# A change to a kernel

A Trainium2 kernel in raw Bass. Each change is traced through the code before it is run; then its result is given, and at the end why.

## The inputs

From the reference program:

~~~python
D_MODEL = 1024
BATCH = 1
SEQ = 512
DEPTH = 1
DEC_BATCH = 8
DEC_SEQ = 8
PAST_LEN = 4096
PAGE_SIZE = 128
N_META = 16
D_MIX = D_MODEL
N_HEADS_DN = 4
DK = 128
DV = 128
DK_TOT = N_HEADS_DN * DK
DV_TOT = N_HEADS_DN * DV
QKV_DIM = 2 * DK_TOT + DV_TOT
SHORT_CONV = 4
CHUNK = 64
C_CONV = D_MIX - DV_TOT
CONV_WIDTH = 31
D_FF = 2816
D_IN = QKV_DIM + DV_TOT + 2 * N_HEADS_DN + 2 * C_CONV
EPS = 1e-6
kernel_name = 'hybrid_gdn_conformer_conv_decoder_step'
_drawn_inputs = setup_inputs
def setup_inputs(seed: int = 0) -> dict:
    key = jax.random.key(seed)
    ks = jax.random.split(key, 25)
    f32 = jnp.float32
    nrm = lambda i, shape, scale: jax.random.normal(ks[i], shape, f32) * scale
    gain = lambda i, shape: 1.0 + 0.05 * jax.random.normal(ks[i], shape, f32)
    a_log = jnp.log(jax.random.uniform(ks[13], (DEPTH, N_HEADS_DN), f32, 1.0, 16.0))
    dt = jnp.exp(jax.random.uniform(ks[14], (DEPTH, N_HEADS_DN), f32, math.log(1e-3), math.log(1e-1)))
    dt_bias = dt + jnp.log(-jnp.expm1(-dt))
    return {
        'x_prompt': nrm(0, (BATCH, SEQ, D_MODEL), 1.0),
        'x_sample': nrm(1, (DEC_BATCH, DEC_SEQ, D_MODEL), 1.0),
        'state_delta': nrm(2, (DEPTH, DEC_BATCH, N_HEADS_DN, DK, DV), 0.5),
        'state_qkv_conv': nrm(3, (DEPTH, DEC_BATCH, SHORT_CONV - 1, QKV_DIM), 1.0),
        'state_conv': nrm(4, (DEPTH, DEC_BATCH, CONV_WIDTH - 1, C_CONV), 1.0),
        'meta_tokens': nrm(5, (N_META, D_MODEL), 1.0),
        'ffn1_norm': gain(6, (DEPTH, D_MODEL)),
        'ffn1_w1': nrm(7, (DEPTH, D_MODEL, D_FF), D_MODEL ** -0.5),
        'ffn1_w3': nrm(8, (DEPTH, D_MODEL, D_FF), D_MODEL ** -0.5),
        'ffn1_w2': nrm(9, (DEPTH, D_FF, D_MODEL), D_FF ** -0.5),
        'mix_norm': gain(10, (DEPTH, D_MODEL)),
        'w_in': nrm(11, (DEPTH, D_MODEL, D_IN), D_MODEL ** -0.5),
        'qkv_conv_w': nrm(12, (DEPTH, SHORT_CONV, QKV_DIM), SHORT_CONV ** -0.5),
        'a_log': a_log,
        'dt_bias': dt_bias,
        'o_norm': gain(15, (DEPTH, DV)),
        'conv_w': nrm(16, (DEPTH, CONV_WIDTH, C_CONV), CONV_WIDTH ** -0.5),
        'conv_b': nrm(17, (DEPTH, C_CONV), 0.02),
        'conv_norm': gain(18, (DEPTH, C_CONV)),
        'w_out': nrm(19, (DEPTH, D_MIX, D_MODEL), D_MIX ** -0.5),
        'ffn2_norm': gain(20, (DEPTH, D_MODEL)),
        'ffn2_w1': nrm(21, (DEPTH, D_MODEL, D_FF), D_MODEL ** -0.5),
        'ffn2_w3': nrm(22, (DEPTH, D_MODEL, D_FF), D_MODEL ** -0.5),
        'ffn2_w2': nrm(23, (DEPTH, D_FF, D_MODEL), D_FF ** -0.5),
        'final_norm': gain(24, (D_MODEL,)),
    }
def setup_inputs(seed=0):
    import zlib
    import numpy as np
    out = dict(_drawn_inputs(seed))
    spreads = {}
    factors = {'o_norm': 3.228, 'conv_b': 4.252, 'conv_norm': 2.72, 'ffn2_norm': 3.381}
    for name, (base, spread) in spreads.items():
        noise = np.random.default_rng([zlib.crc32(name.encode()), seed]).standard_normal(out[name].shape)
        drawn = base * np.exp(spread * noise) if base else spread * noise
        out[name] = __import__('jax').numpy.asarray(drawn.astype(out[name].dtype))
    for name, factor in factors.items():
        out[name] = (out[name] * factor).astype(out[name].dtype)
    return out
~~~

## The kernel

This version passes the check below. Parts that the changes do not touch are left out, as marked.

~~~python
from contextlib import ExitStack
import numpy as np
import concourse.bass as bass
from concourse import mybir
F32 = mybir.dt.float32
F32R = mybir.dt.float32r
ACT = mybir.ActivationFunctionType
ALU = mybir.AluOpType
P = 128
D = 1024
KT = D // P
SEQ_LEN, N_META = 512, 16
# ... lines 13 to 18 stand in the diff
    return (TOK - lo) // 2
FT = 2816 // P
PARTS = [8, 8, 6]
H = 4
NQ = 3 * H
NC_ = 4
SC, CW = 4, 31
EPS = 1e-6
U_FFN1 = 0
FFN_UNITS = 2 * FT + 8 * len(PARTS)
U_GLU = U_FFN1 + FFN_UNITS
U_QKV = U_GLU + 2 * NC_
U_Z = U_QKV + NQ
U_OUT = U_Z + H
U_FFN2 = U_OUT + 8
U_END = U_FFN2 + FFN_UNITS
assert all(u % 4 == 0 for u in (U_FFN1, U_GLU, U_QKV, U_Z, U_OUT, U_FFN2, U_END))
QP = SC - 1 + L
QS = SC - 1 + LB
QE = QP + NB * QS
QO = QE - (SC - 1)
QW = -(-QE // 8) * 8
CP = CW - 1 + L
# ... lines 42 to 44 left out
MAIN = N_META + NB * LB
TILES = [(0, MAIN)] + [(MAIN + 128 * t, 128) for t in range(4)]
NT = len(TILES)
# ... lines 48 to 57 left out
def delta_schedule():
    chain = [[("start", t, i) for i in range(2)]
             + [(part, t, (l, q)) for l in range(1, LEVELS[t]) for part in ("low", "up", "flip")
                for q in range(2) if part != "flip" or l < LEVELS[t] - 1]
             + [("end", t, 0)] for t in range(NT)]
    streams = {
        "p": [("prep", t, i) for t in (0, 2, 4) for i in range(7)],
        "q": [("prep", t, i) for t in (1, 3) for i in range(7)],
        "t": [("tok", t, i) for t in range(NT) for i in range(2)],
        "a": chain[0] + chain[2] + chain[4],
        "b": chain[1] + chain[3],
        "s": [("scan", t, i) for t in range(1, NT) for i in range(7)],
        "f": [("first", 0, i) for i in range(11)],
        "z": [("silu", i, 0) for i in range(H + NC_)],
        "c": [("cast", c, 0) for c in range(NC_)],
# ... lines 73 to 81 left out
for _n, _w in (("ffn1_norm", 8), ("mix_norm", 8), ("ffn2_norm", 8), ("final_norm", 8), ("qkv_conv_w", NQ * SC),
               ("conv_w", NC_ * CW), ("conv_b", NC_), ("conv_norm", NC_), ("o_norm", 1), ("dt_bias", H),
               ("a_log", H), ("w_ba", KT * 2 * H)):
# ... lines 85 to 93 left out
NM = _at
# ... lines 95 to 135 left out
for _n, _w in (("fwd_p", P), ("fwd_s", CS * S_SEQ), ("back_a_p", P_OUT), ("back_b_p", P_OUT), ("back_a_s", LB * S_SEQ),
               ("back_b_s", LB * S_SEQ), ("tap_a_p", P), ("tap_b_p", P), ("tap_a_s", CS * S_SEQ),
               ("tap_b_s", CS * S_SEQ), ("conv_w", NC_ * P)):
# ... lines 139 to 153 left out
def build(nc, weights, x_t, vecs, masks, dfts, hist_q, hist_c, states, y_t, new_state, last_q, last_c):
    ctx = ExitStack()
    with ctx:
        def sb(name, shape, dt=F32, where=ctx):
            return where.enter_context(nc.sbuf_tensor(name, shape, dt))
        def sem(name):
            return ctx.enter_context(nc.semaphore(name))
        h = sb("h", [P, KT, TOK])
        raw = sb("raw", [P, 2, KT, P])
        rstd = sb("rstd", [P, TOK])
        ssum = sb("ssum", [P, TOK])
        sq = sb("sq", [P, 2, TOK])
        overlay = ExitStack()
        sb("work_head", [P, 4, QW], F32, overlay)
        xoc_lo = sb("xoc_lo", [P, NC_, QW], F32R, overlay)
        overlay.close()
        work = sb("work", [P, 8, QW])
        vec = sb("vec", [P, NV])
        mask = sb("mask", [P, NM])
        mean_d = sb("mean_d", [P, P])
        mean_c = sb("mean_c", [P, P])
        ones = sb("ones", [P, P])
        eps = sb("eps", [P, 1])
        overlay = ExitStack()
        xoc_hi = sb("xoc_hi", [P, NC_, TOK], F32R, overlay)
        overlay.close()
# ... lines 180 to 187 stand in the diff
        gcs = sb("gcs", [P, 2 * NT * H + H * NG])
        f_cum, f_rest, f_all, f_kbg = [sb("f_" + n, [P, NT, H]) for n in ("cum", "rest", "all", "kbg")]
        f_group = sb("f_group", [P, H * NG])
        gx = sb("gx", [P, H, NG])
        zone = ExitStack()
        w_hi = sb("w_hi", [P, 4, KT, P], F32R, zone)
        w_lo = sb("w_lo", [P, 4, KT, P], F32R, zone)
        x_hi = sb("x_hi", [P, KT, TOK], F32R, zone)
        x_lo = sb("x_lo", [P, KT, TOK], F32R, zone)
        zone.close()
        zone = ExitStack()
        def ring(name, n):
# ... lines 200 to 215 left out
        g_hi = sb("g_hi", [P, 8, TOK], F32R, zone2)
        g_lo = sb("g_lo", [P, 8, TOK], F32R, zone2)
        tap_spec = {kind + part: sb(f"tap_spec_{kind}{part}", [P, NC_ * P], F32, zone2) for kind in "ps" for part in "ab"}
        dft = sb("dft", [P, NDFT], F32, zone2)
        zone2.close()
        qo = sb("qo", [P, H, TOK], F32, zone2)
        overlay = ExitStack()
        xoh_hi = sb("xoh_hi", [P, H, TOK], F32R, overlay)
        xoh_lo = sb("xoh_lo", [P, H, TOK], F32R, overlay)
        overlay.close()
        kv = sb("kv", [P, 2 * H, TOK], F32, zone2)
        S = sb("S", [P, H, NG, P], F32, zone2)
        z = sb("z", [P, H, TOK], F32, zone2)
        ctx.enter_context(zone2)
        ps = ctx.enter_context(nc.psum_tensor("ps", [P, 4, 2, 512], F32))
        def bank(j):
            return ps[:, j // 2, j % 2, :]
        def heads(j, n):
            return bank(j).rearrange("p (h c) -> p h c", h=H)[:, :, 0:n]
        def v(name, i=0, n=1):
            return vec[:, VEC[name].start + i:VEC[name].start + i + n]
        def m(name, n=P, i=0):
            a = MASK[name].start + i * P
            return mask[0:n, a:a + n]
# ... lines 240 to 242 left out
        def inverse(t):
            return XY[t % 2][0:TILES[t][1], 1]
# ... lines 245 to 255 left out
        def by_channel(ap):
            return ap.rearrange("p (c n) -> p c n", c=NC_)
        window = sq[:, 0, 0:NC_ * P]
        spec_a, spec_b = ssum[:, 0:NC_ * P], sq[:, 1, 0:NC_ * P]
        def tile_mask(name, t, i=0, cols=None):
            n = TILES[t][1]
            a = MASK[name + "4" if t == 0 and name in ("incl", "strict") else name].start + i * P
            return mask[0:n, a:a + (cols or n)]
        def h4(ap, n):
            return ap[:, 0:H * n].rearrange("p (h c) -> p h c", h=H)
        n0 = MAIN
        VX = [work[0:n0, 0:2, :].rearrange("p a b -> p (a b)")[:, 0:NB * P],
              sq[0:n0].rearrange("p a b -> p (a b)")[:, 0:NB * P]]
# ... lines 269 to 278 left out
        unit_done = sem("unit_done")
        psum_free = sem("psum_free")
# ... lines 281 to 283 left out
        rstd_ready = sem("rstd_ready")
        x_hi_ready = sem("x_hi_ready"); x_ready = sem("x_ready")
        silu_done = sem("silu_done"); sr_ready = sem("sr_ready")
        g_hi_ready = sem("g_hi_ready"); g_ready = sem("g_ready")
        wba_hi_ready = sem("wba_hi_ready"); wba_ready = sem("wba_ready")
# ... lines 289 to 291 left out
        ab_ready = sem("ab_ready"); ba_ps = sem("ba_ps"); ba_scaled = sem("ba_scaled"); ba_tok_ps = sem("ba_tok_ps"); gate_act = sem("gate_act"); gates_ready = sem("gates_ready")
        sig_ready = sem("sig_ready"); c_in_ready = sem("c_in_ready")
# ... lines 294 to 305 left out
        for n in ("x_ready", "y_ready", "x_ps", "t1_ps", "t1_ready", "p_ps"):
# ... lines 307 to 318 left out
        def square_place(k, lo=0, stage=0):
            k = k % 6 if stage == 2 else k
            return sq[:, k, lo:] if k < 2 else work[:, k - 2, lo:TOK]
        def tail_cols(half):
            return slice(LATE + half * half_of(LATE), LATE + (half + 1) * half_of(LATE))
        def both(slot, lo=0):
            return ps[:, slot, :, 0:half_of(lo)]
        def two(ap):
            return ap.rearrange("p (a b) -> p a b", a=2)
        @block.sync
        def _(sp):
# ... lines 330 to 353 left out
            sp.dma_start(mask[:], masks).then_inc(hist_in, 16)
# ... lines 355 to 358 left out
            for c in range(NC_):
# ... lines 360 to 362 left out
            with sp.Fori(0, (U_QKV + 4 - 18) // 2) as i:
                load_pair(2 * i + 18)
            with sp.Fori(0, (U_OUT + 2 - U_QKV - 4) // 2) as i:
                load_pair(2 * i + U_QKV + 4)
            sp.wait_ge(conv_ps, NBLK)
            sp.wait_ge(unit_done, U_GLU)
            sp.dma_start(S[:, :, 1:NG, :], states).then_inc(state_in, 16)
            sp.wait_ge(c_in_ready, NC_)
            for c in range(NC_):
# ... lines 372 to 385 left out
            sp.wait_ge(c_stored, 16 * 2 * NC_)
        @block.tensor
        def _(pe):
            def first_pair():
                for k in range(KT):
                    pe.wait_ge(x_ready, k + 1)
                    for u in range(2):
                        for j, (k0, k1) in enumerate(W_PIECES):
                            if k == k0 and j < 2:
                                pe.wait_ge(piece_lo, 2 * j + u + 1)
                            elif k == k0:
                                pe.wait_ge(w_lo_ready, u + 1)
                        for n, (w, x) in enumerate(((w_hi, x_hi), (w_hi, x_lo), (w_lo, x_hi))):
                            for half in range(2):
                                last = nc.tensor.matmul(ps[:, u, half, 0:HALF], w[:, u, k, :],
                                                        x[:, k, half * HALF:(half + 1) * HALF],
                                                        start=(k == 0 and n == 0), stop=(k == KT - 1 and n == 2),
                                                        skip_group_check=True)
                        if k == KT - 1:
                            last.then_inc(unit_done, 1)
            def product(u, slot, kt, xh, xl, k_sem=None, k_base=0, lo=0, out=None, halfway=None):
                w_half = half_of(lo)
                pe.wait_ge(w_lo_ready, u + 1)
                for k in range(kt):
                    if halfway is not None and k == kt // 2:
                        halfway()
                    if k_sem is not None:
                        pe.wait_ge(k_sem, k_base + k + 1)
                    for n, (w, x) in enumerate(((w_hi, xh), (w_hi, xl), (w_lo, xh))):
                        for half in range(2):
                            a = lo + half * w_half
                            last = nc.tensor.matmul(ps[:, slot if out is None else out, half, 0:w_half], w[:, slot, k, :],
                                                    x[:, k, a:a + w_half],
                                                    start=(k == 0 and n == 0), stop=(k == kt - 1 and n == 2),
                                                    skip_group_check=halfway is not None)
                last.then_inc(unit_done, 1)
            def mean_square(stage, u, lo=0):
                w_half = half_of(lo)
                pe.wait_ge(ssum_step, 8 * (stage + 1))
                if u:
                    pe.wait_ge(psum_free, u)
                for half in range(2):
                    a = lo + half * w_half
                    last = nc.tensor.matmul(ps[:, 3, half, 0:w_half], mean_d[:], ssum[:, a:a + w_half],
                                            start=True, stop=True)
                return last
            def ffn(stage, base, g0, k_base, lo=0):
                for p, (u0, n, g) in enumerate(parts(base, g0)):
                    if p == 0:
                        if stage == 0:
                            first_pair()
                            product(u0 + 2, 2, KT, x_hi, x_lo,
                                    halfway=lambda: mean_square(0, 0).then_inc(stats_done, 1))
                            pe.wait_ge(rstd_ready, 1)
                            product(u0 + 3, 3, KT, x_hi, x_lo)
                        for j in range(4 if stage else 0):
                            u = u0 + j
                            if j == 3:
                                pe.wait_ge(rstd_ready, stage + 1)
                            elif stage:
                                pe.wait_ge(psum_free, u0 - 1)
                            product(u, j, KT, x_hi, x_lo, x_ready if j == 0 else None, k_base, lo)
                            if j == 1:
                                mean_square(stage, u0, lo).then_inc(stats_done, 1)
                    with pe.Fori(1 if p == 0 else 0, n // 2) as i:
                        for j in range(4):
                            pe.wait_ge(psum_free, 4 * i + (u0 + j - 3))
                            product(4 * i + (u0 + j), j, KT, x_hi, x_lo, lo=lo)
                    d0 = u0 + 2 * n
                    if d0 + 8 == U_END:
                        for j in range(7):
                            pe.wait_ge(psum_free, d0 + j - 3)
                            product(d0 + j, j % 4, n, g_hi, g_lo, g_ready if j == 0 else None, g, lo)
                        continue
                    with pe.Fori(0, 2) as i:
                        for j in range(4):
                            pe.wait_ge(psum_free, 4 * i + (d0 + j - 3))
                            product(4 * i + (d0 + j), j, n, g_hi, g_lo, g_ready if j == 0 else None, g, lo)
            pe.wait_ge(ones_set, 1)
            ffn(0, U_FFN1, 0, 0)
            for j in range(4):
                u = U_GLU + j
                if j == 3:
# ... lines 469 to 491 stand in the diff
            def mm(out, lhsT, rhs, start=True, stop=True):
                return nc.tensor.matmul(out, lhsT, rhs, start=start, stop=stop, skip_group_check=True)
            ident = m("ident")
            def tap_transforms():
                pe.wait_ge(dft_in, 16)
                pe.wait_ge(psum_free, U_QKV)
                for q, (kind, part) in enumerate((k, a) for k in "ps" for a in "ab"):
                    n = BLOCKS[0 if kind == "p" else -2][2]
                    last = mm(bank(4 + q)[0:n, :], d(f"tap_{part}_{kind}", CW), d("conv_w", CW))
                last.then_inc(taps_ps, 1)
            def window_in(b):
                kind, at, rows, out, cols = BLOCKS[b]
                if b == 0:
                    pe.wait_ge(c_in_ready, NC_)
                    pe.wait_ge(taps_ready, 4)
                else:
                    pe.wait_ge(win_ready, b)
                for c in range(NC_):
# ... lines 510 to 518 left out
            def window_out(b):
# ... lines 520 to 524 left out
                for c in range(NC_):
# ... lines 526 to 538 left out
            def gate_sums():
                pe.wait_ge(s["gx_ready"], 1)
                for t, (c0, n) in enumerate(TILES):
                    g = gate["g"][0:n, t, :]
                    mm(bank(7)[:, H * t:H * (t + 1)], tile_mask("incl", t, cols=P), g)
                    mm(bank(7)[:, H * (NT + t):H * (NT + t + 1)], ones[:] if t else mask[0:n, MASK["same4"]], g)
                mm(bank(7)[:, 2 * NT * H:2 * NT * H + H * NG], ones[0:n0, :],
                   gx[0:n0].rearrange("p h g -> p (h g)")).then_inc(s["gsum_ps"], 1)
            def norm_sums(t, b0, b1):
                n = TILES[t][1]
# ... lines 549 to 555 left out
            def conv_means():
                pe.wait_ge(s["diffs"], 1)
                pe.wait_ge(csq_sum, NC_ - 1)
                for half in range(2):
                    last = mm(ps[:, 3, half, 0:HALF], mean_c[:], ssum[:, half * HALF:(half + 1) * HALF])
                last.then_inc(cn_ps, 1)
            for i in range(NQ + H):
                u = U_QKV + i
                pe.wait_ge(psum_free, u - 3 if i < 2 else u - 1)
                product(u, u % 4, KT, x_hi, x_lo, out=u % 2)
# ... lines 566 to 576 left out
            def prep(t, i):
                c0, n = TILES[t]
                cols = slice(c0, c0 + n)
                b0, b1 = side_banks(t)
                if i == 1:
                    if t < 2:
                        pe.wait_ge(psum_free, U_OUT - 1 + t)
                    elif t == 2 or t == 4:
# ... lines 585 to 599 left out
            def tok(t, i):
                if i:
                    return
                c0, n = TILES[t]
                cols = slice(c0, c0 + n)
# ... lines 605 to 617 left out
            def start(t, i):
                c0, n = TILES[t]
                cols = slice(c0, c0 + n)
                p, a, b, base = chain_at(t)
                if i == 0:
# ... lines 623 to 626 left out
                    elif t == 2:
# ... lines 628 to 633 left out
                else:
                    pe.wait_ge(s["y_first"][p], t // 2 + 1)
                    for q in range(2):
                        if q == 1:
                            if t < 2:
                                pe.wait_ge(s["att_ready"], t + 1)
                            elif t == 2:
# ... lines 641 to 650 left out
            def low(t, lq):
# ... lines 652 to 654 left out
                pe.wait_ge(s["x_ready"][p][q], base + l)
# ... lines 656 to 718 left out
            def out_half(j, k0, k1):
                if j == 0 and k0 == 4:
                    pe.wait_ge(w_lo_ready, U_OUT + 1)
                    pe.wait_ge(s["u_ready"], 3)
                    pe.wait_ge(xoc_ready, NC_)
# ... lines 724 to 793 left out
            for u in range(8):
# ... lines 795 to 800 left out
                if u >= 4:
                    pe.wait_ge(psum_free, U_OUT + u - 3)
                pe.wait_ge(w_lo_ready, U_OUT + u + 1)
                for k in list(range(4, 8) if u >= 2 else ()) + list(range(4)):
                    if u == 0 and k == 0:
                        pe.wait_ge(xoh_ready, NT)
                    xh, xl, kk = (xoh_hi, xoh_lo, k) if k < 4 else (xoc_hi, xoc_lo, k - 4)
                    for r, (w, x) in enumerate(((w_hi, xh), (w_hi, xl), (w_lo, xh))):
                        for half in range(2):
                            a = LATE + half * w_half
                            last = nc.tensor.matmul(ps[:, OUT_SLOT[j], half, 0:w_half], w[:, j, k, :], x[:, kk, a:a + w_half],
                                                    start=(u >= 2 and k == 4 and r == 0), stop=(k == 3 and r == 2),
                                                    skip_group_check=True)
                last.then_inc(unit_done, 1)
            ffn(2, U_FFN2, FT, 16, LATE)
            def last_unit(half, k0, k1):
                n, w_half = PARTS[-1], half_of(LATE)
                a = LATE + half * w_half
                for k in range(k0, k1):
                    for r, (w, x) in enumerate(((w_hi, g_hi), (w_hi, g_lo), (w_lo, g_hi))):
                        last = nc.tensor.matmul(ps[:, 3, half, 0:w_half], w[:, 3, k, :], x[:, k, a:a + w_half],
                                                start=(k == 0 and r == 0), stop=(k == n - 1 and r == 2),
                                                skip_group_check=True)
                return last
            def tail_mean(half, squares, start):
                w_half = half_of(LATE)
                a = LATE + half * w_half
                return nc.tensor.matmul(ps[:, 0, half, 0:w_half], mean_d[:], squares[:, a:a + w_half], start=start,
                                        stop=not start, skip_group_check=True)
            pe.wait_ge(psum_free, U_END - 4)
# ... lines 831 to 834 left out
            pe.wait_ge(psum_free, U_END - 3)
# ... lines 836 to 843 left out
        def _(act):
            def split_hi(u, slot, first=False):
                if not isinstance(u, int):
                    act.wait_ge(raw_in[slot % 2], u * 8 + (16 - 8 * (slot % 2)))
                else:
                    act.wait_ge(raw_in[slot % 2], 16 * (u // 2 + 1))
                if not first:
                    act.wait_ge(unit_done, u - 3)
                nc.scalar.copy(w_hi[:, slot], raw[:, slot % 2]).then_inc(w_hi_ready, 1)
            def prepare(stage, norm, ready, split=True, lo=0):
                for k in range(KT if stage < 3 else KT - 1):
# ... lines 855 to 860 left out
                    if split:
                        nc.scalar.activation(x_hi[:, k, lo:], h[:, k, lo:], ACT.Copy, scale=v(norm, k)).then_inc(x_hi_ready, 1)
            def root(stage, slot=3, lo=0):
                nc.scalar.preload_act_table_set("natural_log_exp_and_others")
                act.wait_ge(stats_done, stage + 1)
                nc.scalar.activation(two(rstd[:, lo:]), both(slot, lo), ACT.Ln, bias=eps[:]).then_inc(log_done, 1)
                act.wait_ge(log_done, stage + 1)
                nc.scalar.activation(rstd[:, lo:], rstd[:, lo:], ACT.Exp, scale=-0.5).then_inc(rstd_ready, 1)
            def hidden(ua, f, gslot, j, lo):
                act.wait_ge(psum_free, ua + 1)
                nc.scalar.activation(work[:, 2 + j, lo:TOK], work[:, j, lo:TOK], ACT.Silu).then_inc(silu_done, 1)
                split_hi(ua + 4, (2 * j) % 4)
                act.wait_ge(psum_free, ua + 2)
                nc.scalar.copy(g_hi[:, gslot, lo:], work[:, 6 + j, lo:TOK]).then_inc(g_hi_ready, 1)
                split_hi(ua + 5, (2 * j + 1) % 4)
            def ffn(base, g0, finish, lo=0):
                for p, (u0, n, g) in enumerate(parts(base, g0)):
# ... lines 878 to 881 left out
                    if p < len(PARTS) - 1:
                        with act.Fori(0, 2) as i:
                            for j in range(4):
                                split_hi(4 * i + (d0 + j + 4), j)
# ... lines 886 to 889 left out
            def hi_piece(u, j):
                k0, k1 = W_PIECES[j]
                act.wait_ge(piece_in[j] if j < 2 else raw_in[u], 16)
                nc.scalar.copy(w_hi[:, u, k0:k1], raw[:, u, k0:k1]).then_inc(piece_hi if j < 2 else w_hi_ready, 1)
            def x_cast(k):
                for q, (k0, k1) in enumerate(X_PIECES):
                    if k == k0:
                        act.wait_ge(x_in[q], 16)
                nc.scalar.activation(x_hi[:, k], h[:, k], ACT.Copy, scale=v("ffn1_norm", k)).then_inc(x_hi_ready, 1)
# ... lines 899 to 905 left out
            x_cast(3)
            hi_piece(0, 2)
            hi_piece(1, 2)
            for k in range(4, KT):
                x_cast(k)
                x_square(k - 4)
            split_hi(2, 2, True)
            x_square(4)
            x_square(5)
            split_hi(3, 3, True)
            x_square(6)
            x_square(7)
# ... lines 918 to 924 stand in the diff
                    def ready(k):
                        if d0 + k + 4 < U_END:
                            split_hi(d0 + k + 4, k % 4)
                        if k == 0 and stage == 3:
                            nc.scalar.preload_act_table_set("natural_log_exp_and_others")
                        act.wait_ge(psum_free, d0 + k + 1)
                    prepare(stage, norm, ready, norm is not None, lo)
                return finish
            ffn(U_FFN1, 0, finish_with(1, "mix_norm"))
            root(1)
            act.wait_ge(pads_set, 1)
            act.wait_ge(hist_in, 16 * (2 + NC_))
# ... lines 937 to 952 stand in the diff
                    for q, (kind, part) in enumerate((k, a) for k in "ps" for a in "ab"):
                        n = BLOCKS[0 if kind == "p" else -2][2]
                        nc.scalar.copy(tap_spec[kind + part][0:n], bank(4 + q)[0:n, :]).then_inc(taps_ready, 1)
                if 1 <= i < 1 + NBLK:
                    b = i - 1
                    rows = BLOCKS[b][2]
                    act.wait_ge(win_ps, b + 1)
                    if b:
                        act.wait_ge(spec_ps, b)
                    nc.scalar.copy(window[0:rows], bank(4)[0:rows, :]).then_inc(win_ready, 1)
                if 3 <= i < 3 + NBLK:
                    b = i - 3
                    out, cols = BLOCKS[b][3:]
                    act.wait_ge(conv_ps, b + 1)
                    y = bank(6)[:, 0:NC_ * P_OUT].rearrange("p (c n) -> p c n", c=NC_)
                    skip = 0
                    if b == 0:
                        skip = N_META
                        nc.scalar.copy(work[:, 4:8, 0:skip], y[:, :, 0:skip])
                    nc.scalar.copy(work[:, 4:8, out + skip:out + cols], y[:, :, skip:cols]).then_inc(conv_ready, 1)
            for i in range(NQ):
                u = U_QKV + i
                split_hi(u + 4, (u + 4) % 4)
                between(i)
                act.wait_ge(psum_free, u + 1)
                e = work[:, i % 2, :]
                nc.scalar.copy(lastq[:, i, 0:3], e[:, L:L + 3])
                nc.scalar.copy(lastq[:, i, 3:27].rearrange("p (b w) -> p b w", b=NB),
# ... lines 981 to 985 left out
                nc.scalar.activation(q[:, MAIN:TOK], a[:, N_META:L], ACT.Silu)
# ... lines 987 to 990 left out
            def gate_factors():
                act.wait_ge(s["diffs"], 1)
                nt = NT * H
# ... lines 994 to 997 left out
            def norm_squares(t):
                c0, n = TILES[t]
                cols = slice(c0, c0 + n)
# ... lines 1001 to 1007 left out
            def norm_factors(t, b0, b1):
                n = TILES[t][1]
                p = t % 2
                act.wait_ge(s["norms_ps"], t + 1)
                for q, b in enumerate((b0, b1)):
# ... lines 1013 to 1017 left out
            def conv_squares(c):
                if c == 3:
                    act.wait_ge(csq_sum, 1)
                nc.scalar.activation(sq[:, (c - 1) % 2, :] if c else ssum[:], work[:, 4 + c, 0:TOK], ACT.Square,
# ... lines 1022 to 1037 left out
            nc.scalar.activation(two(ssum[:]), ps[:, 3, :, 0:HALF], ACT.Ln, bias=eps[:]).then_inc(c_factor, 1)
# ... lines 1039 to 1042 left out
            def prep(t, i):
                c0, n = TILES[t]
# ... lines 1045 to 1053 left out
            def start(t, i):
                n = TILES[t][1]
# ... lines 1056 to 1059 left out
            def turned(t, l, q):
                n = TILES[t][1]
                p, a, b, base = chain_at(t)
                act.wait_ge(s["x_ps"][p][q], base + l + 1)
                nc.scalar.copy(pair(XY[p][:, 0], q, n), half_bank(a + q, 0, n)).then_inc(s["x_ready"][p][q], 1)
            def flip(t, lq):
                turned(t, *lq)
            def end(t, i):
                n = TILES[t][1]
# ... lines 1069 to 1081 left out
            def scan(t, i):
                c0, n = TILES[t]
# ... lines 1084 to 1095 left out
            def first(_, i):
                t, n = 0, n0
                sums = ps[:, 3, :, 0:4 * n].rearrange("p b (h x c) -> p b h x c", h=2, x=2)
# ... lines 1099 to 1115 left out
            def silu(i, _):
                if i < H:
                    act.wait_ge(psum_free, U_Z + i + 1)
                    nc.scalar.activation(z[:, i, :], z[:, i, :], ACT.Silu).then_inc(z_ready, 1)
                else:
                    c = i - H
                    act.wait_ge(c_scaled, c + 1)
                    nc.scalar.activation(work[:, 4 + c, LATE:TOK], work[:, 4 + c, LATE:TOK], ACT.Silu,
                                         scale=v("conv_norm", c)).then_inc(c_act, 1)
            def cast(c, _):
                if c == 0:
                    act.wait_ge(c_stored, 16 * 2 * NC_)
                act.wait_ge(c_act, c + 1)
                nc.scalar.copy(xoc_hi[:, c, LATE:], work[:, 4 + c, LATE:TOK]).then_inc(xo_hi_ready, 1)
            def x_heads(t):
                lo, hi = max(LATE, TILES[t][0]), sum(TILES[t])
                if t == 0:
                    act.wait_ge(s["tok_ready"], NT)
                    act.wait_ge(s["kk_ps"], NT)
                    act.wait_ge(s["gram_ps"], NT)
# ... lines 1136 to 1138 left out
                nc.scalar.copy(xoh_hi[:, :, lo:hi], qo[:, :, lo:hi]).then_inc(xo_hi_ready, 1)
            def weights_split(j, _):
                if j == 0:
                    act.wait_ge(s["gates_ps"], NT)
                if j == 2:
                    act.wait_ge(s["att_ready"], NT)
                    act.wait_ge(s["es_ready"], NT)
                if j == 3:
                    act.wait_ge(s["at_ready"], NT)
                split_hi(U_OUT + j, j)
# ... lines 1149 to 1157 left out
            act.wait_ge(s["s_ready"], NT)
            act.dma_start(new_state[:, :, 0], S[:, :, 0]).then_inc(state_out, 16)
            def out_tile(k):
                split_hi(U_OUT + 4 + k, k % 4)
                act.wait_ge(psum_free, U_OUT + k + 1)
# ... lines 1163 to 1166 left out
            for half in range(2):
# ... lines 1168 to 1172 left out
                nc.scalar.activation(rstd[:, cols], ps[:, 0, half, 0:half_of(LATE)], ACT.Ln, bias=eps[:]).then_inc(log_done, 1)
                act.wait_ge(log_done, 4 + half)
                nc.scalar.activation(rstd[:, cols], rstd[:, cols], ACT.Exp, scale=-0.5).then_inc(rstd_ready, 1)
        @block.vector
        def _(dve):
            V = nc.vector
            count = [0]
            def link(ins):
                count[0] += 1
                ins.then_inc(link_s, 1)
                dve.wait_ge(link_s, count[0])
            def split_lo(u, slot):
                dve.wait_ge(w_hi_ready, u + 1)
                V.tensor_tensor(w_lo[:, slot], raw[:, slot % 2], w_hi[:, slot].bitcast(F32),
                                ALU.subtract).then_inc(w_lo_ready, 1)
            def rest_of_x(k, norm, at, lo=0):
                dve.wait_ge(x_hi_ready, at + k + 1)
                V.scalar_tensor_tensor(x_lo[:, k, lo:], h[:, k, lo:], v(norm, k), x_hi[:, k, lo:].bitcast(F32),
                                       ALU.mult, ALU.subtract).then_inc(x_ready, 1)
            def rms_factor(stage):
                dve.wait_ge(rstd_ready, stage + 1)
            def scaled(out, u, slot, lo=0):
                dve.wait_ge(unit_done, u + 1)
                return V.tensor_tensor(two(out), both(slot, lo), two(rstd[:, lo:]), ALU.mult)
            def hidden(ua, f, gslot, j, lo):
                scaled(work[:, j, lo:TOK], ua, 2 * j, lo).then_inc(psum_free, 1)
                split_lo(ua + 4, 2 * j)
                dve.wait_ge(silu_done, f + 1)
                V.tensor_tensor(work[:, 4 + j, lo:TOK], work[:, 2 + j, lo:TOK], rstd[:, lo:], ALU.mult).then_inc(sr_ready, 1)
                dve.wait_ge(sr_ready, f + 1)
                dve.wait_ge(unit_done, ua + 2)
                V.tensor_tensor(two(work[:, 6 + j, lo:TOK]), both(2 * j + 1, lo), two(work[:, 4 + j, lo:TOK]),
                                ALU.mult).then_inc(psum_free, 1)
                split_lo(ua + 5, 2 * j + 1)
                dve.wait_ge(g_hi_ready, f + 1)
                V.tensor_tensor(g_lo[:, gslot, lo:], work[:, 6 + j, lo:TOK], g_hi[:, gslot, lo:].bitcast(F32),
                                ALU.subtract).then_inc(g_ready, 1)
            def add_to_h(u, slot, k, factor, lo=0):
                dve.wait_ge(unit_done, u + 1)
                dve.wait_ge(psum_free, u - 7)
                V.scalar_tensor_tensor(two(h[:, k, lo:]), both(slot, lo), factor, two(h[:, k, lo:]), ALU.mult,
                                       ALU.add).then_inc(psum_free, 1)
            def ffn(base, g0, norm, at, lo=0):
                for p, (u0, n, g) in enumerate(parts(base, g0)):
# ... lines 1217 to 1233 left out
            V.memset(mean_c[:], 1.0 / (NC_ * P))
# ... lines 1235 to 1237 left out
            V.memset(ba[:], 0.0).then_inc(pads_set, 1)
            def lo_piece(u, j):
# ... lines 1240 to 1244 left out
                V.tensor_tensor(w_lo[:, u, k0:k1], raw[:, u, k0:k1], w_hi[:, u, k0:k1].bitcast(F32),
                                ALU.subtract).then_inc(piece_lo if j < 2 else w_lo_ready, 1)
            for j in range(2):
                lo_piece(j, 0)
                rest_of_x(j, "ffn1_norm", 0)
            lo_piece(0, 1)
            lo_piece(1, 1)
            rest_of_x(2, "ffn1_norm", 0)
            rest_of_x(3, "ffn1_norm", 0)
            lo_piece(0, 2)
            lo_piece(1, 2)
            for k in range(4, KT):
                rest_of_x(k, "ffn1_norm", 0)
# ... lines 1258 to 1277 stand in the diff
            for c in range(NC_):
# ... lines 1279 to 1288 stand in the diff
                V.tensor_tensor(c_ext[:, c, CW - 1:CW - 1 + N_META], a[:, 0:N_META], b[:, 0:N_META], ALU.mult)
                V.tensor_tensor(c_ext[:, c, CW - 1 + N_META:CP], a[:, MAIN:TOK], b[:, MAIN:TOK], ALU.mult)
                V.tensor_tensor(c_ext[:, c, CP:CE].rearrange("p (b w) -> p b w", b=NB)[:, :, CW - 1:CS],
                                a[:, SAMP:MAIN].rearrange("p (b w) -> p b w", b=NB),
                                b[:, SAMP:MAIN].rearrange("p (b w) -> p b w", b=NB), ALU.mult).then_inc(c_in_ready, 1)
                if c == 2:
                    dve.wait_ge(gate_act, 3)
                    link(V.scalar_tensor_tensor(gate["t2"][:], gate["g"][:], 0.0, gate["t3"][:], ALU.max, ALU.add))
                    V.scalar_tensor_tensor(gate["g"][:], gate["t2"][:], -1.0,
                                           expa[:].unsqueeze(1).to_broadcast([P, NT, H]), ALU.mult,
                                           ALU.mult).then_inc(gates_ready, 1)
            def between(i):
                if 2 <= i < 2 + NBLK:
# ... lines 1302 to 1312 left out
            dve.wait_ge(c_in_ready, NC_)
            for i in range(2):
                last = V.memset(work[:, i, 0:SC - 1], 0.0)
            link(last)
            for i in range(NQ):
                u = U_QKV + i
# ... lines 1319 to 1324 left out
                V.tensor_tensor(e[:, 3:3 + N_META], ps[:, u % 2, 0, 0:N_META], rstd[:, 0:N_META], ALU.mult)
                V.tensor_tensor(e[:, 3 + N_META:QP - HALF], ps[:, u % 2, 0, MAIN:HALF], rstd[:, MAIN:HALF], ALU.mult)
                V.tensor_tensor(e[:, QP - HALF:QP], ps[:, u % 2, 1, 0:HALF], rstd[:, HALF:TOK], ALU.mult)
                V.tensor_tensor(e[:, QP:QE].rearrange("p (b w) -> p b w", b=NB)[:, :, SC - 1:QS],
                                ps[:, u % 2, 0, SAMP:MAIN].rearrange("p (b w) -> p b w", b=NB),
                                rstd[:, SAMP:MAIN].rearrange("p (b w) -> p b w", b=NB), ALU.mult).then_inc(psum_free, 1)
                dve.wait_ge(psum_free, u + 1)
                if i >= 2:
                    dve.wait_ge(q_ready, i - 1)
                link(V.tensor_scalar(a[:, 0:QO], e[:, 0:QO], v("qkv_conv_w", SC * i), None, ALU.mult))
                for j in range(1, SC):
                    ins = V.scalar_tensor_tensor(a[:, 0:QO], e[:, j:j + QO], v("qkv_conv_w", SC * i + j), a[:, 0:QO],
                                                 ALU.mult, ALU.add)
                    if j < SC - 1:
                        link(ins)
# ... lines 1340 to 1343 left out
            def z_scaled(i):
                scaled(z[:, i, :], U_Z + i, (U_Z + i) % 2).then_inc(psum_free, 1)
            def gate_sums():
                dve.wait_ge(s["gsum_ps"], 1)
                link(V.tensor_copy(gcs[:], bank(7)[:, 0:2 * NT * H + H * NG]))
                nt = NT * H
                V.tensor_tensor(f_kbg[:].rearrange("p t h -> p (t h)"), gcs[:, nt:2 * nt], gcs[:, 0:nt],
                                ALU.subtract).then_inc(s["diffs"], 1)
            def qk_scaled(t):
                c0, n = TILES[t]
                cols = slice(c0, c0 + n)
# ... lines 1355 to 1373 left out
            V.memset(h4(work[:, 2, :], n0)[:, :, 0:SAMP], 0.0)
            V.memset(h4(work[:, 3, :], n0)[:, :, 0:SAMP], 0.0).then_inc(zeros_set, 1)
            def prep(t, i):
                c0, n = TILES[t]
                p = t % 2
                b0, b1 = side_banks(t)
                if i == 2:
# ... lines 1381 to 1383 left out
                    for hd in range(H):
                        last = V.tensor_scalar(E_[p][0:n, hd, 0:n], heads(b0, n)[0:n, hd, :],
                                               gcs[0:n, H * t + hd:H * t + hd + 1], 0.0, ALU.subtract, ALU.min)
# ... lines 1387 to 1398 left out
            def tok(t, i):
                n = TILES[t][1]
# ... lines 1401 to 1416 left out
            def start(t, i):
                n = TILES[t][1]
# ... lines 1419 to 1425 left out
                link(V.tensor_tensor(T1[p][0:n, :, 0:n], AT[p][0:n, :, 0:n], over_heads(m("levels", n, 0), n), ALU.mult))
# ... lines 1427 to 1430 left out
                V.tensor_tensor(inverse(t)[:, :, 0:n], over_heads(m("ident", n), n), T1[p][0:n, :, 0:n],
                                ALU.subtract).then_inc(s["y_first"][p], 1)
# ... lines 1433 to 1440 left out
            def up(t, lq):
# ... lines 1442 to 1450 left out
                V.tensor_tensor(y, y, half_bank(a + q, 1, n), ALU.subtract).then_inc(s["y_ready"][p][q], 1)
# ... lines 1452 to 1462 left out
            def scan(t, i):
                c0, n = TILES[t]
                cols = slice(c0, c0 + n)
                p = t % 2
                if i == 1:
# ... lines 1468 to 1473 left out
                    V.tensor_tensor(VN[:], U_[p][:], heads(6, P), ALU.add).then_inc(s["vn_ready"], 1)
# ... lines 1475 to 1489 left out
            def first(_, i):
# ... lines 1491 to 1500 left out
                if i == 4:
                    dve.wait_ge(s["att4_ps"], 1)
                    dve.wait_ge(s["os_ready"], 1)
                    V.tensor_tensor(qo[:, :, cols], heads(6, n), h4(work[:, 2, :], n), ALU.add).then_inc(s["o_evac"], 1)
# ... lines 1505 to 1508 left out
                if i >= 7:
# ... lines 1510 to 1512 left out
                    V.tensor_tensor(S[:, hd, 1:NG, :], S[:, hd, 1:NG, :],
                                    ps[:, 3].rearrange("p a (g c) -> p (a g) c", g=4), ALU.add).then_inc(s["s4_ready"], 1)
            def silu(i, _):
                if i >= H:
                    c = i - H
                    dve.wait_ge(c_factor, 2)
                    V.scalar_tensor_tensor(work[:, 4 + c, LATE:TOK], work[:, 4 + c, LATE:TOK], v("conv_b", c), ssum[:, LATE:],
                                           ALU.add, ALU.mult).then_inc(c_scaled, 1)
            def cast(c, _):
# ... lines 1522 to 1527 left out
                V.tensor_tensor(xoc_lo[:, c, LATE:TOK], work[:, 4 + c, LATE:TOK], xoc_hi[:, c, LATE:].bitcast(F32),
                                ALU.subtract).then_inc(xoc_ready, 1)
            def x_heads(t):
                lo, hi = max(LATE, TILES[t][0]), sum(TILES[t])
                dve.wait_ge(xo_hi_ready, NC_ + t + 1)
                V.tensor_tensor(xoh_lo[:, :, lo:hi], qo[:, :, lo:hi], xoh_hi[:, :, lo:hi].bitcast(F32),
                                ALU.subtract).then_inc(xoh_ready, 1)
# ... lines 1535 to 1553 left out
            dve.wait_ge(psum_free, U_END - 8)
            for half in range(2):
                cols = tail_cols(half)
                dve.wait_ge(half_done, half + 1)
                V.scalar_tensor_tensor(h[:, 7, cols], ps[:, 3, half, 0:half_of(LATE)], 0.5, h[:, 7, cols], ALU.mult,
                                       ALU.add).then_inc(tail_h, 1)
            for half in range(2):
                cols = tail_cols(half)
                dve.wait_ge(rstd_ready, 4 + half)
# ... lines 1563 to 1568 left out
        def _(pool):
            G = nc.gpsimd
            count = [0]
            def link(ins):
                count[0] += 1
                ins.then_inc(pool_s, 1)
                pool.wait_ge(pool_s, count[0])
            def sum_squares(stage, lo=0):
                for k in range(KT if stage < 3 else KT - 1):
# ... lines 1578 to 1582 left out
                    else:
                        pool.wait_ge(ssum_step, 8 * stage + k)
                        G.tensor_tensor(ssum[:, lo:], ssum[:, lo:], square_place(k, lo, stage), ALU.add).then_inc(ssum_step, 1)
# ... lines 1586 to 1588 left out
            pool.wait_ge(hist_in, 16 * (2 + NC_))
# ... lines 1590 to 1594 left out
            def prep(t, i):
                c0, n = TILES[t]
# ... lines 1597 to 1605 left out
                if i == 5:
# ... lines 1607 to 1612 left out
                    G.tensor_tensor(e[:, :, 0:n], e[:, :, 0:n], qo[:, :, c0:c0 + n], ALU.mult).then_inc(s["qg_ready"], 1)
            for c in range(1, NC_):
# ... lines 1615 to 1617 left out
                G.tensor_tensor(ssum[:], ssum[:], sq[:, (c - 1) % 2, :], ALU.add).then_inc(csq_sum, 1)
            def spread(hd):
                n = n0
                if hd == 0:
                    pool.wait_ge(s["vn_ready"], 1)
                    pool.wait_ge(s["qk_normed"], NT)
# ... lines 1624 to 1650 left out
def unit_list(i):
# ... lines 1652 to 1656 left out
    def add(w, r0, rows, c0):
# ... lines 1658 to 1680 left out
def kernel(**inputs):
# ... lines 1682 to 1693 left out
    ba = i["w_in"][0][:, (NQ + H) * P:(NQ + H) * P + 2 * H]
# ... lines 1695 to 1721 left out
~~~

## The check

Each version is built for the chip and then run in the instruction-level simulator with its race detector on. The run must end, and the outputs must be finite and agree with the reference within bounds. A version can fail by a data race, a semaphore race, a deadlock, NaN or inf, wrong values, a read of memory that it has not written, or a refusal by the build. The simulator fills memory that was never written with NaN and refuses most reads of bytes that still belong to an earlier tile.

## Change 1, to the kernel above

~~~diff
--- before.py
+++ after.py
@@ -13,6 +13,7 @@
 L = SEQ_LEN + N_META
 NB, LB = 8, 8
 TOK = L + NB * LB
+FOURTH = TOK // 4
 HALF = TOK // 2
 LATE = N_META
 def half_of(lo):
@@ -180,8 +181,8 @@
         c_ext = sb("c_ext", [P, NC_, CE])
         hq = sb("hq", [P, NQ, NB * (SC - 1)])
         lastq = sb("lastq", [P, NQ, (1 + NB) * (SC - 1)])
-        wba_hi = sb("wba_hi", [P, KT, 2 * H], F32R)
-        wba_lo = sb("wba_lo", [P, KT, 2 * H], F32R)
+        wba = sb("wba", [P, KT, 4 * H], F32R)
+        sel = sb("sel", [4 * H, 2 * H])
         gate = {n: sb("gate_" + n, [P, NT, H]) for n in ("beta", "g", "t1", "t2", "t3")}
         ba = sb("ba", [P, NT, 2 * H])
         expa = sb("expa", [P, H])
@@ -469,23 +470,22 @@
                     pe.wait_ge(wba_ready, 1)
                     pe.wait_ge(rstd_ready, 2)
                     for k in range(KT):
-                        for r, (w, x) in enumerate(((wba_hi, x_hi), (wba_hi, x_lo), (wba_lo, x_hi))):
-                            for half in range(2):
-                                last = nc.tensor.matmul(ps[0:2 * H, 3, half, 0:HALF], w[:, k, :],
-                                                        x[:, k, half * HALF:(half + 1) * HALF],
-                                                        start=(k == 0 and r == 0), stop=(k == 7 and r == 2))
+                        for r, x in enumerate((x_hi, x_lo)):
+                            for q in range(4):
+                                last = nc.tensor.matmul(ps[0:4 * H, 2 + q // 2, q % 2, HALF:HALF + FOURTH], wba[:, k, :],
+                                                        x[:, k, q * FOURTH:(q + 1) * FOURTH], start=(k == 0 and r == 0),
+                                                        stop=(k == KT - 1 and r == 1), skip_group_check=True)
                     last.then_inc(ba_ps, 1)
-                    pe.wait_ge(ba_scaled, 1)
-                    for t, (c0, n) in enumerate(TILES):
-                        last = nc.tensor.transpose(ps[0:n, 3, 0, 8 * t:8 * t + 8], work[0:2 * H, 7, c0:c0 + n],
-                                                   mask[0:2 * H, 0:2 * H])
-                    last.then_inc(ba_tok_ps, 1)
-                    pe.wait_ge(ab_ready, 1)
                 else:
                     pe.wait_ge(psum_free, u - 3)
                 product(u, j, KT, x_hi, x_lo, x_ready if j == 0 else None, 8)
                 if j == 1:
                     mean_square(1, U_GLU).then_inc(stats_done, 1)
+            pe.wait_ge(ba_scaled, 1)
+            for t, (c0, n) in enumerate(TILES):
+                last = nc.tensor.matmul(ps[0:n, 0, 0, HALF + 8 * t:HALF + 8 * t + 8], work[0:4 * H, 7, c0:c0 + n], sel[:],
+                                        start=True, stop=True, skip_group_check=True)
+            last.then_inc(ba_tok_ps, 1)
             for u in range(U_GLU + 4, U_QKV):
                 pe.wait_ge(psum_free, u - 3)
                 product(u, u % 4, KT, x_hi, x_lo)
@@ -918,7 +918,7 @@
             act.wait_ge(vec_in, 16)
             act.wait_ge(ones_set, 1)
             nc.scalar.activation(expa[:], v("a_log", 0, H), ACT.Exp)
-            nc.scalar.copy(wba_hi[:], v("w_ba", 0, KT * 2 * H).rearrange("p (k c) -> p k c", k=KT)).then_inc(wba_hi_ready, 1)
+            nc.scalar.copy(wba[:, :, 0:2 * H], v("w_ba", 0, KT * 2 * H).rearrange("p (k c) -> p k c", k=KT)).then_inc(wba_hi_ready, 1)
             root(0)
             def finish_with(stage, norm, lo=0):
                 def finish(d0):
@@ -937,16 +937,16 @@
             for c in range(NC_):
                 u = U_GLU + 2 * c
                 split_hi(u + 4, (u + 4) % 4)
+                act.wait_ge(psum_free, u + 2)
+                nc.scalar.activation(work[:, 1 + 2 * (c % 2), 0:TOK], work[:, 1 + 2 * (c % 2), 0:TOK],
+                                     ACT.Sigmoid).then_inc(sig_ready, 1)
+                split_hi(u + 5, (u + 5) % 4)
                 if c == 1:
                     act.wait_ge(ab_ready, 1)
                     nc.scalar.activation(gate["beta"][:], ba[:, :, 0:H], ACT.Sigmoid).then_inc(gate_act, 1)
                     nc.scalar.activation(gate["t2"][:], gate["t1"][:], ACT.Exp, scale=-1.0).then_inc(gate_act, 1)
                     act.wait_ge(gate_act, 2)
                     nc.scalar.activation(gate["t3"][:], gate["t2"][:], ACT.Ln, bias=1.0).then_inc(gate_act, 1)
-                act.wait_ge(psum_free, u + 2)
-                nc.scalar.activation(work[:, 1 + 2 * (c % 2), 0:TOK], work[:, 1 + 2 * (c % 2), 0:TOK],
-                                     ACT.Sigmoid).then_inc(sig_ready, 1)
-                split_hi(u + 5, (u + 5) % 4)
             def between(i):
                 if i == 0:
                     act.wait_ge(taps_ps, 1)
@@ -1258,20 +1258,23 @@
             split_lo(2, 2)
             split_lo(3, 3)
             dve.wait_ge(wba_hi_ready, 1)
-            V.tensor_tensor(wba_lo[:], v("w_ba", 0, KT * 2 * H).rearrange("p (k c) -> p k c", k=KT),
-                            wba_hi[:].bitcast(F32), ALU.subtract).then_inc(wba_ready, 1)
+            V.tensor_tensor(wba[:, :, 2 * H:], v("w_ba", 0, KT * 2 * H).rearrange("p (k c) -> p k c", k=KT),
+                            wba[:, :, 0:2 * H].bitcast(F32), ALU.subtract).then_inc(wba_ready, 1)
             rms_factor(0)
             ffn(U_FFN1, 0, "mix_norm", 8)
             rms_factor(1)
             dve.wait_ge(pads_set, 1)
             dve.wait_ge(hist_in, 16 * (2 + NC_))
+            V.tensor_tensor(sel[:], mask[0:4 * H, 0:2 * H], mask[0:4 * H, 2 * H:4 * H], ALU.add)
+            def gate_scaled():
+                dve.wait_ge(ba_ps, 1)
+                V.tensor_tensor(work[0:4 * H, 7, 0:TOK].rearrange("p (a b c) -> p a b c", a=2, b=2),
+                                ps[0:4 * H, 2:4, :, HALF:HALF + FOURTH],
+                                rstd[0:4 * H, :].rearrange("p (a b c) -> p a b c", a=2, b=2), ALU.mult).then_inc(ba_scaled, 1)
             def gate_inputs():
-                dve.wait_ge(ba_ps, 1)
-                V.tensor_tensor(two(work[0:2 * H, 7, 0:TOK]), ps[0:2 * H, 3, :, 0:HALF], two(rstd[0:2 * H, :]),
-                                ALU.mult).then_inc(ba_scaled, 1)
                 dve.wait_ge(ba_tok_ps, 1)
-                V.tensor_copy(ba[:, 1:NT, :], ps[:, 3, 0, 8:40].rearrange("p (t c) -> p t c", t=4))
-                link(V.tensor_copy(ba[0:n0, 0, :], ps[0:n0, 3, 0, 0:8]))
+                V.tensor_copy(ba[:, 1:NT, :], ps[:, 0, 0, HALF + 8:HALF + 40].rearrange("p (t c) -> p t c", t=4))
+                link(V.tensor_copy(ba[0:n0, 0, :], ps[0:n0, 0, 0, HALF:HALF + 8]))
                 link(V.tensor_tensor(gate["g"][:], ba[:, :, H:2 * H],
                                      v("dt_bias", 0, H).unsqueeze(1).to_broadcast([P, NT, H]), ALU.add))
                 V.scalar_tensor_tensor(gate["t1"][:], gate["g"][:], -1.0, gate["g"][:], ALU.mult, ALU.max).then_inc(ab_ready, 1)
@@ -1279,10 +1282,12 @@
                 u = U_GLU + 2 * c
                 a, b = work[:, 2 * (c % 2), :], work[:, 1 + 2 * (c % 2), :]
                 scaled(a[:, 0:TOK], u, u % 4).then_inc(psum_free, 1)
+                if c == 1:
+                    gate_scaled()
                 split_lo(u + 4, (u + 4) % 4)
+                scaled(b[:, 0:TOK], u + 1, (u + 1) % 4).then_inc(psum_free, 1)
                 if c == 1:
                     gate_inputs()
-                scaled(b[:, 0:TOK], u + 1, (u + 1) % 4).then_inc(psum_free, 1)
                 split_lo(u + 5, (u + 5) % 4)
                 dve.wait_ge(sig_ready, c + 1)
                 dve.wait_ge(psum_free, u + 2)
~~~

### Trace

1. The diff, hunk by hunk.
- Adds `FOURTH = TOK // 4` = 148 (TOK = 592, HALF = 296).
- `wba_hi`/`wba_lo` merge into `wba` [P, 8, 16] F32R; new `sel` [16, 8] F32.
- PE, j == 3 of the GLU loop: gate matmuls now write `ps[0:16, 2 + q//2, q%2, 296:444]` (banks 4 to 7). The transposes and the waits on `ba_scaled` and `ab_ready` leave this spot. After the loop, five matmuls with `sel` write `ps[0:n, 0, 0, 296+8t:304+8t]` (bank 0), then `ba_tok_ps`.
- ACT writes `wba[:, :, 0:8]`.
- ACT gate block for c == 1 moves after the Sigmoid and `split_hi(u + 5)`.
- DVE writes `wba[:, :, 8:]` and `sel`; `gate_inputs` splits into `gate_scaled` (reads banks 4 to 7) and `gate_inputs` (reads bank 0).
- DVE loop, c == 1: `gate_scaled` after `scaled(a)`, `gate_inputs` after `scaled(b)`.

2. Numbers. FFN_UNITS = 44 + 24 = 68, so U_GLU = 68 and U_QKV = 76. GLU unit u writes slot u % 4, banks 2·slot and 2·slot+1. HALF + FOURTH = 444 ≤ 512 and HALF + 40 = 336 ≤ 512, so each output stays in one bank. MAIN = 80; tiles start at 0, 80, 208, 336, 464 and end at 592. SBUF grows by `sel` only, 32 bytes per partition.

3. `wba`. ACT writes columns 0:8 and increments `wba_hi_ready`. DVE waits for it, writes 8:16 and increments `wba_ready`. PE has `pe.wait_ge(wba_ready, 1)` before the first read. The stationary `wba[:, k, :]` is [128, 16] F32R against F32R `x`. Both halves are written before the read.

4. Arithmetic. Rows 0:8 hold hi·(x_hi + x_lo), rows 8:16 hold lo·(x_hi + x_lo). The old transpose used `mask[0:8, 0:8]` as identity; with identity at the start of `mask`, `sel[p, c]` is 1 for p = c or p = c + 8, and the matmul adds row c to row c + 8. The layout of `MASK` is left out. The rearrange `(a b c)` with a = 2, b = 2 gives token (2a + b)·148 + c, which matches slot 2 + q//2, half q%2. The columns agree.

5. `sel` order. DVE writes it after `dve.wait_ge(hist_in, ...)`, with no increment of its own. PE reads it after `pe.wait_ge(ba_scaled, 1)`, raised by a later DVE instruction. The Trainium skill, page "PSUM — Partial Sum Buffer", states that the VectorE queue is strict FIFO and that increments attached to an engine instruction fire on its completion. The order therefore leans on the queue alone; this is a weaker point, kept for the ranking.

6. Written-bits. Product 70 finished its group in banks 4 and 5 before the gate matmuls, which follow in PE program order. Their `start=True` clears bits on quadrant 0 but leaves data in 0:296 readable. Product 71 then starts in banks 6 and 7 after the gate group has ended, and leaves 296:444 intact. In bank 0 each `sel` matmul has start and stop, so nothing accumulates. Product 72 afterwards writes only 0:296. No sum is lost.

7. Gate matmuls against the DVE read of slot 2. PE order: product 68, 69, `mean_square(1)`, `psum_free ≥ 67`, product 70 (`unit_done` = 71), then waits on `wba_ready ≥ 1` and `rstd_ready ≥ 2`, then 32 matmuls into banks 4 and 5 interleaved with 32 into 6 and 7.
DVE at c = 1: `scaled(a[:, 0:TOK], 70, 2)` waits only `unit_done ≥ 71` and reads `both(2)`, columns 0:296 of banks 4 and 5 on all 128 partitions.
Does anything keep PE out of banks 4 and 5 during that read? PE would need `psum_free ≥ 71`; the j == 3 branch has no `psum_free` wait. DVE waits for `ba_ps` only inside `gate_scaled`, after this read. `rstd_ready ≥ 2` is met before DVE enters the loop. The TensorE write on partitions 0:16 and the VectorE read share quadrant 0 of banks 4 and 5 with no order. The page cited in step 5 warns that two engines on one bank and quadrant collide even at disjoint columns. In the old code these matmuls went to slot 3 only. This is a bank conflict.

8. `gate_scaled` against product 71. After `ba_ps`, PE goes straight to `product(71, 3, ...)`; the removed `pe.wait_ge(ba_scaled, 1)` and `pe.wait_ge(ab_ready, 1)` stood in front of it. Its only wait is `w_lo_ready ≥ 72`, raised long before. It issues 48 matmuls of 296 columns into banks 6 and 7, all partitions. DVE waits `ba_ps ≥ 1` and reads `ps[0:16, 2:4, :, 296:444]`, which includes banks 6 and 7, quadrant 0. The same increment releases both sides, and DVE never waits `unit_done ≥ 72` before this read. A second unordered pair on the same banks results.

9. `gate_inputs` against product 72. The `sel` matmuls in bank 0 follow `ba_scaled`, raised after DVE's read of slot 0 for unit 68 in queue order. Then PE waits `psum_free ≥ 69` and `w_lo_ready ≥ 73`, both raised at c = 0, and writes bank 0, columns 0:296. DVE waits `ba_tok_ps ≥ 1` and copies columns 296:336 of bank 0. The wait on `ab_ready` that kept PE away is gone, so a third overlap follows at once after `ba_tok_ps`.

10. Deadlock check. PE needs `ba_scaled` after unit 71; DVE raises it after `unit_done ≥ 71` and `ba_ps`, both earlier on PE. `split_lo(74)` needs ACT `split_hi(74)`, which needs `unit_done ≥ 71`. `scaled(b)` for 71 gives `psum_free` = 72, releasing the Sigmoid at c = 1. `gate_inputs` needs `ba_tok_ps`, independent of ACT. `split_hi(75)` needs `unit_done ≥ 72`; then ACT waits `ab_ready`, raised before `split_lo(75)`. At c = 2 DVE waits `gate_act ≥ 3`, met at the end of ACT's c = 1. No cycle forms.

11. `gate_act`. Increments come from beta, t2, then t3 after `act.wait_ge(gate_act, 2)`; the value 2 needs both earlier ones and 3 needs all. The counts are unchanged by the move.

12. Uninitialised bytes. `gate_scaled` reads only partitions 0:16, columns 296:444, all written. `gate_inputs` reads 304:336 on 128 partitions (tiles 1 to 4, n = 128) and 296:304 on 80 partitions (tile 0). `work[0:16, 7, 0:592]` is written before the `sel` matmuls read it.

13. Weighing. The values, waits and shapes hold. The first fault in program order is step 7, the gate matmuls in banks 4 and 5 beside the read of unit 70; it is unordered on every schedule. Steps 8 and 9 repeat the pattern, each released by one shared increment, so overlap is close to certain. The `sel` order of step 5 would fall in the same class. The accesses touch disjoint columns, so the result depends on the detector tracking banks, which the check names. The version is expected to fail by a PSUM bank conflict.

Verdict before the run: it fails with a data race (chance of passing: 14 in 100).

### Result

The version failed with a data race.

~~~text
PsumBankConflict: PSUM bank conflict (core 0): DVE READ(ps) and the earlier PE WRITE(ps) both use PSUM bank 4, partitions 0-31, and nothing orders them: the earlier instruction is PE instruction #3341 and engine DVE is only synchronized with PE instructions through #3316.
Prior Instruction I-1941 :  PE Matmult out=[dt.float32@ps_set+2344:[[4096, 16], [1, 148]]] in=[dt.float32r@x_hi_set+1776:[[4736, 128], [1, 148]], dt.float32r@wba_set+48:[[128, 128], [1, 16]]] start_tensor_calc=False stop_tensor_calc=False tile_size=(128, 32) tile_position=(0, 0) 
Current Instruction I-8068 : DVE TensorTensor wait:S[unit_done]>=71 out=[dt.float32@work_set+1248:[[4992, 128], [1, 592]]] in=[dt.float32@ps_set+2048:[[4096, 128], [512, 2], [1, 296]], dt.float32@rstd_set:[[592, 128], [1, 592]]] op=AluOpType.mult  update:S[psum_free]++1
~~~

## Trying a fix

Step 7 found this fault. DVE's read of unit 70 (`unit_done` >= 71) overlaps the PE gate matmul #3341 in bank 4, partitions 0-31; DVE is synchronized only through PE #3316. The gate needs `psum_free` >= 71. Steps 8 and 9 need `ba_scaled` before product 71 and `ab_ready` before product 72.

~~~diff
--- before.py
+++ after.py
@@ -468,4 +468,5 @@
                 u = U_GLU + j
                 if j == 3:
+                    pe.wait_ge(psum_free, u)
                     pe.wait_ge(wba_ready, 1)
                     pe.wait_ge(rstd_ready, 2)
@@ -477,4 +478,5 @@
                                                         stop=(k == KT - 1 and r == 1), skip_group_check=True)
                     last.then_inc(ba_ps, 1)
+                    pe.wait_ge(ba_scaled, 1)
                 else:
                     pe.wait_ge(psum_free, u - 3)
@@ -487,4 +489,5 @@
                                         start=True, stop=True, skip_group_check=True)
             last.then_inc(ba_tok_ps, 1)
+            pe.wait_ge(ab_ready, 1)
             for u in range(U_GLU + 4, U_QKV):
                 pe.wait_ge(psum_free, u - 3)
~~~

Each DVE read of a shared bank now ends before PE writes there: `psum_free` >= 71 covers unit 70, `ba_scaled` covers banks 4 to 7, and `ab_ready` covers bank 0. No cycle forms: DVE raises each count from PE work already issued, and `split_hi(74)` needs only `unit_done` >= 71. The remaining risk is the identity assumed at the start of `mask`, or a fault hidden in the left-out lines; both look small. Chance of passing: 88 in 100.

The patched version passed the check.

The run confirms that the three waits are enough together; none was tested alone, and the patched version was not run on a chip. It cures the fault. The forecast's "`split_hi(74)` needs only `unit_done` >= 71" is false: `act.wait_ge(raw_in[slot % 2], ...)` comes first. The patch gives up overlap: unit 71 waits for `gate_scaled`, and unit 72 for `gate_inputs`. The later `ba_scaled` wait is now redundant.

## Why change 1 failed

The rule comes from the message and from the Trainium skill, page "PSUM — Partial Sum Buffer". Two engines on one bank and 32-partition quadrant must be ordered, even at disjoint columns. On the chip an overlap raises a collision error and colliding readers mostly get wrong data, so the fault is not one of the simulator alone.

Before the change these matmuls used slot 3, behind `rstd_ready >= 2`.

The trace in hindsight. Step 7 decided it.

Step 13 is wrong that the check names bank tracking: the printed check names a race detector and data races, not PSUM banks. Its statement that the waits hold is wrong too: steps 7 to 9 each rest on a wait that is missing. Steps 8 and 13 also speak of one increment that releases both sides, but in the failing version PE goes on in program order after the gate matmuls and after the `sel` matmuls, and waits on neither `ba_ps` nor `ba_tok_ps`. The conflicts that these steps name do not depend on either point.

Step 4 rested on the left-out `MASK` layout; the patched version keeps the same `sel` line and agrees with the reference.

Step 5's doubt is settled for the checker only: `sel` is still written without an increment in the patched version.

The second and third faults, of steps 8 and 9, were never reported by a run: the one message printed names only the conflict of step 7. The patched version has neither, since it orders product 71 behind `ba_scaled` and product 72 behind `ab_ready`.

To carry over. When a matmul output is moved into spare columns of a PSUM bank that another unit uses, list every VectorE or ScalarE access, read or write, to that bank and quadrant, and every TensorE write there that may run beside the read of the new output. For each pair on two engines, find what orders one against the other, since disjoint columns give no protection.
